# A change to a kernel

A Trainium2 kernel in raw Bass. Each change is traced through the code before it is run; then its result is given, and at the end why.

## The inputs

From the reference program:

~~~python
D_MODEL = 1024
BATCH = 1
SEQ = 256
DEPTH = 2
MIX_WIDTH = D_MODEL // 4
HEAD_DIM = 64
N_BRANCH = 4
A_WIDTH = MIX_WIDTH
A_GROUPS = A_WIDTH // HEAD_DIM
A_GROUP_DIM = A_WIDTH // A_GROUPS
A_CHUNK = 128
B_HEADS = MIX_WIDTH // HEAD_DIM
B_HEAD_DIM = HEAD_DIM
B_ROT_DIM = B_HEAD_DIM // 4
MOBA_BLOCK = 256
MOBA_TOPK = 3
MOBA_QBLK = 32
C_WIDTH = MIX_WIDTH
CONV_WIDTH = 3
D_HEADS = MIX_WIDTH // HEAD_DIM
D_NOPE = 64
D_ROPE = 32
D_V = 64
D_Q_LORA = 192
D_KV_LORA = 128
MLA_QBLK = 128
D_FF = 4 * D_MODEL
ROPE_THETA = 500000.0
NORM_EPS = 1e-6
SPLIT_SIZES = (A_WIDTH, A_WIDTH,
               B_HEADS * B_HEAD_DIM, B_HEADS * B_HEAD_DIM, B_HEADS * B_HEAD_DIM,
               C_WIDTH, C_WIDTH, C_WIDTH,
               D_Q_LORA, D_KV_LORA, D_ROPE,
               N_BRANCH * D_MODEL)
IN_COLS = (2 * A_WIDTH + 3 * B_HEADS * B_HEAD_DIM + 3 * C_WIDTH
           + D_Q_LORA + D_KV_LORA + D_ROPE + N_BRANCH * D_MODEL)
F32 = jnp.float32
def setup_inputs(seed: int = 0) -> dict:
    key = jax.random.key(seed)
    ks = jax.random.split(key, 20)
    L = DEPTH
    def nrm(k, shape, fan_in):
        return jax.random.normal(k, shape, F32) * (fan_in ** -0.5)
    def gain(k, shape):
        return 1.0 + 0.05 * jax.random.normal(k, shape, F32)
    return {
        'x': jax.random.normal(ks[0], (BATCH, SEQ, D_MODEL), F32),
        'g_pre_mix': gain(ks[1], (L, D_MODEL)),
        'w_in': nrm(ks[2], (L, D_MODEL, IN_COLS), D_MODEL),
        'a_ln_g': gain(ks[3], (L, A_WIDTH)),
        'a_ln_b': 0.02 * jax.random.normal(ks[4], (L, A_WIDTH), F32),
        'a_w_s': nrm(ks[5], (L, A_GROUPS, A_CHUNK, A_CHUNK), A_CHUNK),
        'a_b_s': gain(ks[6], (L, A_GROUPS, A_CHUNK)),
        'c_w_conv': nrm(ks[7], (L, CONV_WIDTH, C_WIDTH), CONV_WIDTH),
        'd_q_norm_g': gain(ks[8], (L, D_Q_LORA)),
        'd_w_uq': nrm(ks[9], (L, D_Q_LORA, D_HEADS, D_NOPE + D_ROPE), D_Q_LORA),
        'd_kv_norm_g': gain(ks[10], (L, D_KV_LORA)),
        'd_w_ukv': nrm(ks[11], (L, D_KV_LORA, D_HEADS, D_NOPE + D_V), D_KV_LORA),
        'w_branch': nrm(ks[12], (L, N_BRANCH, MIX_WIDTH, D_MODEL), MIX_WIDTH),
        'w_out': nrm(ks[13], (L, D_MODEL, D_MODEL), D_MODEL),
        'g_post_mix': gain(ks[14], (L, D_MODEL)),
        'g_pre_mlp': gain(ks[15], (L, D_MODEL)),
        'w_mlp_in': nrm(ks[16], (L, D_MODEL, D_FF), D_MODEL),
        'w_mlp_out': nrm(ks[17], (L, D_FF, D_MODEL), D_FF),
        'g_post_mlp': gain(ks[18], (L, D_MODEL)),
    }
def setup_inputs(seed=0):
    import zlib
    import numpy as np
    out = dict(_drawn_inputs(seed))
    spreads = {}
    factors = {'a_ln_g': 3.367, 'a_ln_b': 8.0, 'd_q_norm_g': 8.0, 'd_kv_norm_g': 4.335, 'a_b_s': 2.882}
    for name, (base, spread) in spreads.items():
        noise = np.random.default_rng([zlib.crc32(name.encode()), seed]).standard_normal(out[name].shape)
        drawn = base * np.exp(spread * noise) if base else spread * noise
        out[name] = __import__('jax').numpy.asarray(drawn.astype(out[name].dtype))
    for name, factor in factors.items():
        out[name] = (out[name] * factor).astype(out[name].dtype)
    return out
~~~

## The kernel

This version passes the check below. Parts that the changes do not touch are left out, as marked.

~~~python
from contextlib import ExitStack
import concourse.bass as bass
from concourse import mybir
F32 = mybir.dt.float32
F32R = mybir.dt.float32r
ALU = mybir.AluOpType
ACT = mybir.ActivationFunctionType
P = 128
NORM_EPS = 1e-6
LN_EPS = 1e-5
GELU_CUBE = 0.044715
GELU_SCALE = 0.7978845608028654
B_ROT = 16
D_NOPE, D_ROPE, D_V = 64, 32, 64
Q_LORA, KV_LORA = 192, 128
MASKED = -3.0e38
def hybrid_trunk(nc: bass.Bass, x_in: bass.AP, g_pre_mix: bass.AP, w_in: bass.AP, a_ln_g: bass.AP,
                 a_ln_b: bass.AP, a_w_s: bass.AP, a_b_s: bass.AP, c_w_conv: bass.AP,
                 d_q_norm_g: bass.AP, d_w_uq: bass.AP, d_kv_norm_g: bass.AP, d_w_ukv: bass.AP,
                 w_branch: bass.AP, w_out: bass.AP, g_post_mix: bass.AP, g_pre_mlp: bass.AP,
                 w_mlp_in: bass.AP, w_mlp_out: bass.AP, g_post_mlp: bass.AP,
                 rope_tables: bass.AP, out: bass.AP):
    L, D, _ = w_in.shape
    S = x_in.shape[1]
    T = S // P
    KT = D // P
    MIX = w_branch.shape[2]
    FT = MIX // P
    NB = w_branch.shape[1]
    HEADS, HD = MIX // 64, 64
    FF = w_mlp_in.shape[2]
    A_GROUPS = a_w_s.shape[1]
    D_IN = Q_LORA + KV_LORA + D_ROPE
    QK = D_NOPE + D_ROPE
    assert (T, KT, FT, NB, HEADS, A_GROUPS) == (2, 8, 2, 4, 4, 4)
    COL_AV, COL_C, COL_D = MIX, 5 * MIX, 8 * MIX
    COL_GATE = COL_D + D_IN
    CHUNK = 2048
    FFC = CHUNK // KT
    STEPS = FF // FFC
    C_D, C_FEAT, C_GATE, C_BRANCH, C_OUT, C_MLP = 4, 8, 12, 28, 32, 36
    CHUNKS = C_MLP + 2 * STEPS
    C_IN2, C_LOOP = C_MLP + 2, C_MLP + 4
    RAW, RING = 4, 4
    HALVES = 2 * CHUNKS
    assert CHUNKS % RING == 0 and STEPS % 2 == 0
    CONSTS = 9
    with ExitStack() as ctx:
        def sb(name, shape, dt=F32):
            return ctx.enter_context(nc.sbuf_tensor(name, shape, dt))[:]
        def sem(name):
            return ctx.enter_context(nc.semaphore(name))
        psum = ctx.enter_context(nc.psum_tensor("banks", [P, 8, 512], F32))[:]
# ... lines 54 to 63 left out
        proj = sb("proj", [P, T, 4 * MIX])
# ... lines 65 to 79 left out
        w_uq = th1[:, 704:704 + 2 * HEADS * QK].rearrange("p (k n) -> p k n", k=2)
# ... lines 81 to 89 left out
        a_out = u_tmp
        av2 = sb("av2", [P, T, MIX])
        av_tmp = sb("av_tmp", [P, T, MIX])
        o_sb = av_tmp
        vD = sb("vD", [P, T, HEADS * D_V])
        qTB = sb("qTB", [P, FT, S])
        kTB = sb("kTB", [P, FT, S])
        qTD = sb("qTD", [P, HEADS, S])
        kTD = sb("kTD", [P, HEADS, S])
        cqT = qTD[:, 0:2, :]
        ckvT = qTD[:, 2, :]
        probs = sb("probs", [P, 2, 3 * P])
        probsT = sb("probsT", [P, 2, 3 * P])
# ... lines 103 to 106 left out
        ident = sb("ident", [P, P])
# ... lines 108 to 122 left out
        row_sum = sb("row_sum", [P, 2, T, HEADS])
        inv_sum = sb("inv_sum", [P, 2, T, HEADS])
# ... lines 125 to 151 left out
        ws_masked = sem("ws_masked")
# ... lines 153 to 165 left out
        ln_mv_ready = sem("ln_mv_ready")
        ln_ms_ready = sem("ln_ms_ready")
# ... lines 168 to 195 left out
        a_out_ready = sem("a_out_ready")
        scores_psum = sem("scores_psum")
        scores_masked = sem("scores_masked")
        probs_ready = sem("probs_ready")
        probsT_psum = sem("probsT_psum")
        probsT_copied = sem("probsT_copied")
        attn_psum = sem("attn_psum")
        inv_sum_ready = sem("inv_sum_ready")
        attn_ready = sem("attn_ready")
        attnT_psum = sem("attnT_psum")
        brT_hi_ready = sem("brT_hi_ready")
        brT_lo_ready = sem("brT_lo_ready")
        gate_ready = sem("gate_ready")
# ... lines 209 to 211 left out
        unit_added = sem("unit_added")
# ... lines 213 to 223 left out
        hidden_lo_ready = sem("hidden_lo_ready")
        stored = sem("stored")
        wait_passed = sem("wait_passed")
        SQUARES = [(0, "x", 0, 0)]
        for l in range(L):
            SQUARES += [(l, "x", 0, 1), (l, "y", 0, 0), (l, "x", 1, 0), (l, "y", 0, 1), (l, "x", 1, 1), (l, "y", 1, 0)]
            SQUARES += [(l + 1, "x", 0, 0), (l, "y", 1, 1)] if l + 1 < L else [(l, "y", 1, 1)]
        TAIL = 3
        PROJ_ORDER = ([(g, t) for g in range(2) for t in range(T)], [(g, t) for t in range(T) for g in range(2)])
        ORDER_C, ORDER_A, ORDER_B, ORDER_D = range(4)
        UNITS = [(i, t, h) for i in range(2) for t in range(T) for h in range(2)]
        UNITS += [(i, t, h) for t in range(T) for i in range(2, NB) for h in range(2)]
        FREES_CHUNK = [UNITS.index(u) for u in ((0, 1, 1), (1, 1, 1), (2, 1, 1), (3, 1, 1))]
        UNIT_PSUM = [n for n in range(len(UNITS)) if n not in FREES_CHUNK]
# ... lines 238 to 243 left out
        PAIRS = STEPS // 2 - 2
# ... lines 245 to 250 left out
        def shape_of(c):
            if c < C_D or C_GATE <= c < C_BRANCH:
                return 4, 512
            if c < C_FEAT:
                return 2, D_IN
            if c < C_BRANCH:
                return KT, 256
            if c < C_MLP:
                return 2, D
            return (KT, FFC) if c < C_IN2 or (c % 2 == 0 and c < CHUNKS - 3) else (2, D)
        def size_of(c):
            k, n = shape_of(c)
            return k * n
        def view(buf, c):
            k, n = shape_of(c)
            return buf[:, c % RING, 0:k * n].rearrange("p (k n) -> p k n", k=k)
        def both(c):
            return view(w_hi, c), view(w_lo, c)
        def nth(l, per_layer, i):
            return l * per_layer + i + 1
        def used(l, c):
            return nth(l, CHUNKS, c) + RING
        def split_done(l, c):
            return nth(l, HALVES, 2 * c + 1) + 2 * RING
        def row_half(k, t, h):
            return 4 * k + 2 * t + h
        def hidden_slot(k):
            return 4 if k == STEPS - 1 else 2 * (k % 2)
        def columns(h):
            return slice(h * (D // 2), (h + 1) * (D // 2))
        def apart(eng):
            eng.sem_inc(wait_passed, 1)
# ... lines 283 to 285 left out
            def load(l, c, src, i=0):
                k, n = shape_of(c)
                for h in range(2):
                    q = 2 * c + h
                    sp.wait_ge(lo_ready, nth(l, HALVES, q + 8 * i) + 2 * RING - RAW)
                    if c == C_GATE - 1:
                        apart(sp)
                    dst = raw[:, q % RAW, 0:k * n // 2].rearrange("p (k n) -> p k n", k=k // 2)
                    sp.dma_start(dst, src[:, h * k // 2:(h + 1) * k // 2, :]).then_inc(raw_landed[q % RAW], 16)
# ... lines 295 to 361 left out
        def _(act):
            def split_half(l, c, h, i=0):
                q = 2 * c + h
                act.wait_ge(raw_landed[q % RAW], 16 * (l * (HALVES // RAW) + i * (8 // RAW) + q // RAW + 1))
                if h == 0:
                    act.wait_ge(chunk_used, nth(l, CHUNKS, c + 4 * i))
                n = size_of(c) // 2
                nc.scalar.copy(w_hi[:, c % RING, h * n:(h + 1) * n], raw[:, q % RAW, 0:n]).then_inc(hi_ready, 1)
            def split(l, c, i=0):
                for h in range(2):
                    split_half(l, c, h, i)
            def x_squares(l, k, t):
                for h in range(2):
                    if k == 0:
                        act.wait_ge(x_landed[2 * t + h], 16)
                    act.wait_ge(x_updated, nth(l, 8, row_half(0, t, h)) + (4 if k == 0 else 8))
                    nc.scalar.activation(xn[:, t, columns(h)], x[:, t, columns(h)], ACT.Square,
                                         scale=float(D) ** -0.5, accum_out=ss[:, t, h:h + 1]
                                         ).then_inc(ss_ready, 1)
            def y_square(l, k, t, h):
                if t == T - 1 and h == 1:
                    act.wait_ge(chunk_used, used(l, (C_MLP if k == 0 else CHUNKS) - 1))
                else:
                    act.wait_ge(y_psum, nth(l, 6, 3 * k + 2 * t + h))
                nc.scalar.activation(xn[:, t, columns(h)], psum[:, 2 * t + h, :], ACT.Square,
                                     scale=float(D) ** -0.5, accum_out=ss[:, T + t, h:h + 1]
                                     ).then_inc(ss_ready, 1)
            def xT_evacuate(l, k, t):
                for b in range(2):
                    act.wait_ge(xT_psum, nth(l, 8, row_half(k, t, b)))
                    nc.scalar.copy(xT_hi[:, 4 * b:4 * b + 4, t * P:(t + 1) * P],
                                   psum[:, 4 + 2 * t + b, :].rearrange("p (k n) -> p k n", k=4)
                                   ).then_inc(xT_hi_ready, 1)
            def gate_tanh(l, g, t):
                if t == 0:
                    act.wait_ge(gate_psum, nth(l, 8, g))
                else:
                    act.wait_ge(chunk_used, used(l, C_GATE + 2 * g + 1))
                nc.scalar.activation(gate_v[:, g // 2, 2 * t + g % 2, :], psum[:, 6 + t, :], ACT.Tanh,
                                     scale=0.5).then_inc(gate_ready, 1)
            def merged_hi(l, t):
                for b in range(2):
                    act.wait_ge(mergedT_psum, nth(l, 4, 2 * t + b))
                    nc.scalar.activation(xT_hi[:, 4 * b:4 * b + 4, t * P:(t + 1) * P],
                                         psum[:, 2 + 2 * t + b, :].rearrange("p (k n) -> p k n", k=4),
                                         ACT.Copy, scale=0.5).then_inc(mergedT_hi_ready, 1)
            def head_exp(l, h):
                for t in range(T):
                    act.wait_ge(scores_masked, nth(l, 16, 2 * h + t))
                    part = probs[:, h % 2, 0:P] if t == 0 else probs[:, h % 2, P:3 * P]
                    nc.scalar.activation(part, part, ACT.Exp, bias=neg_max[:, h % 2, t:t + 1], scale=-1.0,
                                         accum_out=row_sum[:, h // 4, t, h % 4:h % 4 + 1]).then_inc(probs_ready, 1)
            def head_copy(l, h):
                act.wait_ge(probsT_psum, nth(l, 8, h))
                nc.scalar.copy(probsT[:, h % 2, :], psum[:, 2, 0:3 * P]).then_inc(probsT_copied, 1)
            def branch_hi(l, i, src):
                nc.scalar.copy(brT_hi[:, FT * i:FT * i + FT, :].rearrange("p f n -> p (f n)"), src
                               ).then_inc(brT_hi_ready, 1)
            def side_step(l, s):
# ... lines 421 to 444 left out
                if s == 10:
# ... lines 446 to 449 left out
                    nc.scalar.activation(cqT[0:Q_LORA - P, 1, :], psum[0:Q_LORA - P, 5, 0:S], ACT.Copy,
                                         scale=vec_cols[0:Q_LORA - P, 7:8]).then_inc(d_latentT_copied, 1)
                if s == 11:
                    for t in range(T):
# ... lines 454 to 482 left out
                if s == 16:
                    act.wait_ge(a_out_ready, nth(l, 1, 0))
                    branch_hi(l, 0, a_out)
                if s in (20, 24):
                    n = (s - 20) // 4
                    act.wait_ge(attnT_psum, nth(l, 2, n))
                    branch_hi(l, (1, 3)[n], psum[:, 4, :])
                if C_GATE < s <= C_BRANCH and (s - C_GATE) % 2 == 0:
                    gate_tanh(l, (s - C_GATE) // 2 - 1, 1)
            def proj_copy(l, g, t):
                if t == 0:
                    act.wait_ge(proj0_psum, nth(l, 2, g))
                else:
                    act.wait_ge(chunk_used, used(l, 2 * g + 1))
                nc.scalar.copy(proj[:, t, 512 * g:512 * g + 512], psum[:, 2 * t + g, :]).then_inc(proj_copied, 1)
            x_squares(0, 0, 0)
            for l in range(L):
# ... lines 500 to 554 left out
                def hidden_copy(t):
                    if t == 0:
                        act.wait_ge(hidden0_psum, nth(l, 1, 0))
                    else:
                        act.wait_ge(chunk_used, used(l, C_MLP + 1))
                    nc.scalar.copy(hidden_rows[:, t, 0:2 * FFC], psum[:, 2 * t, :]).then_inc(hidden_copied, 1)
# ... lines 561 to 565 left out
                def hidden_hi(k, i=0):
                    if k < 2:
                        act.wait_ge(hiddenT_psum, nth(l, 2, k))
                        bank = 1 + 2 * k
                    else:
                        act.wait_ge(chunk_used, used(l, C_MLP + 2 * k - (2 if k == STEPS - 1 else 1) + 4 * i))
                        bank = 4 + k % 2
                    nc.scalar.activation(hidden_relu[:, k % 2, :], psum[:, bank, :], ACT.Relu
                                         ).then_inc(relu_ready, 1)
                    act.wait_ge(relu_ready, nth(l, STEPS, k + 2 * i))
                    nc.scalar.activation(brT_hi[:, hidden_slot(k):hidden_slot(k) + 2, :].rearrange("p f n -> p (f n)"),
                                         hidden_relu[:, k % 2, :], ACT.Square).then_inc(hidden_hi_ready, 1)
# ... lines 578 to 602 left out
        def _(dve):
            v = nc.vector
            def split_half(l, c, h, i=0):
                q = 2 * c + h
                dve.wait_ge(hi_ready, nth(l, HALVES, q + 8 * i))
                n = size_of(c) // 2
                cut = slice(h * n, (h + 1) * n)
                v.tensor_tensor(w_lo[:, c % RING, cut], raw[:, q % RAW, 0:n],
                                w_hi[:, c % RING, cut].bitcast(F32), ALU.subtract).then_inc(lo_ready, 1)
            def split(l, c, i=0):
                for h in range(2):
                    split_half(l, c, h, i)
            def normalise(l, k, t):
                if (l, k) == (0, 0):
                    dve.wait_ge(gain_psum, 2)
                else:
                    dve.wait_ge(gain_pre_landed, 16 * (2 * l + k))
                dve.wait_ge(rstd_ready, SQUARES.index((l, "x", k, t)) + 1)
                for h in range(2):
                    gain = psum[:, 6 + h, :] if (l, k) == (0, 0) else gain_pre[:, columns(h)]
                    v.scalar_tensor_tensor(xn[:, t, columns(h)], x[:, t, columns(h)], rstd[:, t:t + 1],
                                           gain, ALU.mult, ALU.mult).then_inc(xn_ready, 1)
            def xT_evacuate(l, k, t):
                for b in range(2):
                    dve.wait_ge(xT_hi_ready, nth(l, 8, row_half(k, t, b)))
                    cut = slice(t * P, (t + 1) * P)
                    v.tensor_tensor(xT_lo[:, 4 * b:4 * b + 4, cut],
                                    psum[:, 4 + 2 * t + b, :].rearrange("p (k n) -> p k n", k=4),
                                    xT_hi[:, 4 * b:4 * b + 4, cut].bitcast(F32), ALU.subtract
                                    ).then_inc(xT_lo_ready, 1)
            def scale_y(l, k, t, h):
                dve.wait_ge(gain_post_landed, 16 * nth(l, 2, k))
                dve.wait_ge(ss_ready, 2 * SQUARES.index((l, "y", k, t)) + h + 1)
                v.tensor_tensor(xn[:, t, columns(h)], psum[:, 2 * t + h, :], gain_post[:, columns(h)], ALU.mult
                                ).then_inc(y_scaled, 1)
            def residual(l, k, t):
                dve.wait_ge(rstd_ready, SQUARES.index((l, "y", k, t)) + 1)
                for h in range(2):
                    dve.wait_ge(y_scaled, nth(l, 8, row_half(k, t, h)))
                    v.scalar_tensor_tensor(x[:, t, columns(h)], xn[:, t, columns(h)], rstd[:, T + t:T + t + 1],
                                           x[:, t, columns(h)], ALU.mult, ALU.add).then_inc(x_updated, 1)
            def rope(l, x1, x2, cos, sin, shape, products, n, per_layer):
                size = 1
# ... lines 646 to 653 left out
                v.tensor_tensor(tmp[2], x2, cos, ALU.mult)
                v.tensor_tensor(tmp[3], x1, sin, ALU.mult).then_inc(products, 1)
                dve.wait_ge(products, nth(l, per_layer, n))
                return tmp
            def table(offset, half, shape):
                t = tables[:, :, offset:offset + half]
                return t.unsqueeze(2).broadcast_to(shape) if len(shape) == 4 else t
            def head_mask(l, h):
                scale = -(float(HD) ** -0.5 if h < 4 else float(QK) ** -0.5)
                dve.wait_ge(scores_psum, nth(l, 8, h))
                bank = psum[:, h % 2, :]
                apart(dve)
                v.tensor_tensor_reduce(probs[:, h % 2, 0:P], bank[:, 0:P], causal[:, P:2 * P], scale, 3.0e38,
                                       ALU.add, ALU.min, neg_max[:, h % 2, 0:1]).then_inc(scores_masked, 1)
                v.tensor_tensor_reduce(probs[:, h % 2, P:3 * P], bank[:, P:3 * P], causal, scale, 3.0e38,
                                       ALU.add, ALU.min, neg_max[:, h % 2, 1:2]).then_inc(scores_masked, 1)
            def branch_lo(l, i, order, src):
                dve.wait_ge(brT_hi_ready, nth(l, 4, order))
                flat = "p f n -> p (f n)"
                v.tensor_tensor(brT_lo[:, FT * i:FT * i + FT, :].rearrange(flat), src,
                                brT_hi[:, FT * i:FT * i + FT, :].rearrange(flat).bitcast(F32), ALU.subtract
                                ).then_inc(brT_lo_ready, 1)
            def side_step(l, s):
                if s == 4:
                    dve.wait_ge(proj_copied, nth(l, 4, 3))
                    qk = proj[:, :, MIX:3 * MIX].rearrange("p t (h e) -> p t h e", e=HD)
                    h = B_ROT // 2
                    shape = [P, T, 2 * HEADS, h]
# ... lines 682 to 686 left out
                if s == 5:
                    dve.wait_ge(av_squared, nth(l, 1, 0))
                    v.tensor_scalar(av2, av_tmp, GELU_CUBE, 1.0, ALU.mult, ALU.add).then_inc(av_poly, 1)
                    dve.wait_ge(av_poly, nth(l, 1, 0))
                    v.tensor_tensor(av_tmp, av2, proj[:, :, 0:MIX], ALU.mult).then_inc(av_inner, 1)
                if s == 6:
                    dve.wait_ge(av_tanh, nth(l, 1, 0))
# ... lines 694 to 702 left out
                if s == 7:
                    dve.wait_ge(ln_rstd_ready, nth(l, 1, 0))
                    for t in range(T):
                        v.tensor_scalar(av2[:, t, :], av2[:, t, :], ln_mv[:, t, 0:1], ln_rstd[:, t:t + 1],
                                        ALU.subtract, ALU.mult).then_inc(ln_centred, 1)
                    dve.wait_ge(ln_centred, nth(l, 2, 1))
                    dve.wait_ge(side_landed, 16 * nth(l, 14, 13))
                    wide = [P, T, MIX]
                    v.tensor_tensor(av2, av2, ln_g.unsqueeze(1).broadcast_to(wide), ALU.mult).then_inc(ln_scaled, 1)
                    dve.wait_ge(ln_scaled, nth(l, 1, 0))
                    v.tensor_tensor(av2, av2, ln_b.unsqueeze(1).broadcast_to(wide), ALU.add).then_inc(ln_ready, 1)
# ... lines 714 to 721 left out
                if s == 11:
# ... lines 723 to 741 left out
                    dve.wait_ge(conv_tap, nth(l, 3, 2))
                    v.tensor_tensor(conv, conv, banks[0], ALU.mult).then_inc(c_out_ready, 1)
                if s == 12:
                    dve.wait_ge(qkvD_copied, nth(l, 1, 0))
# ... lines 746 to 757 left out
                    v.tensor_tensor(kD[:, :, :, D_NOPE:D_NOPE + h], tmp[0], tmp[1], ALU.subtract)
                    v.tensor_tensor(kD[:, :, :, D_NOPE + h:QK], tmp[2], tmp[3], ALU.add).then_inc(ropeD_ready, 1)
                    dve.wait_ge(u_squared, nth(l, 1, 0))
                    v.tensor_scalar(u2, u_tmp, GELU_CUBE, 1.0, ALU.mult, ALU.add).then_inc(u_poly, 1)
                    dve.wait_ge(u_poly, nth(l, 1, 0))
                    v.tensor_tensor(u_tmp, u2, psum[:, 3, :], ALU.mult).then_inc(u_inner, 1)
                if s == 13:
                    dve.wait_ge(u_tanh, nth(l, 1, 0))
                    v.scalar_tensor_tensor(u2, u_tmp, 1.0, psum[:, 3, :], ALU.add, ALU.mult).then_inc(u_gelu, 1)
                if s == 14:
                    branch_lo(l, 2, ORDER_C, conv.rearrange("p f n -> p (f n)"))
                if 14 <= s < 22:
                    head_mask(l, s - 14)
                if s == 15:
                    dve.wait_ge(sv_psum, nth(l, 1, 0))
                    dve.wait_ge(u_gelu, nth(l, 1, 0))
                    four = [P, FT, T, P]
                    sv = psum[:, 4, :].rearrange("p (f t n) -> p f t n", f=FT, t=T)
                    v.tensor_tensor(a_out.rearrange("p (f t n) -> p f t n", f=FT, t=T), sv,
                                    bias_s.unsqueeze(2).broadcast_to(four), ALU.add).then_inc(sv_biased, 1)
                    dve.wait_ge(sv_biased, nth(l, 1, 0))
                    v.scalar_tensor_tensor(a_out, u2, 0.5, a_out, ALU.mult, ALU.mult).then_inc(a_out_ready, 1)
                if s == 16:
                    branch_lo(l, 0, ORDER_A, a_out)
                if s in (19, 23):
                    n = (s - 19) // 4
                    dve.wait_ge(probs_ready, nth(l, 16, 8 * n + 7))
                    v.reciprocal(inv_sum[:, n], row_sum[:, n]).then_inc(inv_sum_ready, 1)
                    dve.wait_ge(inv_sum_ready, nth(l, 2, n))
                    dve.wait_ge(attn_psum, nth(l, 8, 4 * n + 3))
                    four = [P, T, HEADS, HD]
                    bank = psum[:, (3, 5)[n], :].rearrange("p (t h e) -> p t h e", t=T, h=HEADS)
                    v.tensor_tensor(o_sb.rearrange("p t (h e) -> p t h e", h=HEADS), bank,
                                    inv_sum[:, n].unsqueeze(3).broadcast_to(four), ALU.mult
                                    ).then_inc(attn_ready, 1)
                if s in (20, 24):
                    n = (s - 20) // 4
                    branch_lo(l, (1, 3)[n], (ORDER_B, ORDER_D)[n], psum[:, 4, :])
            def gate_unit(l, n):
                i, t, h = UNITS[n]
                if n in FREES_CHUNK:
                    dve.wait_ge(chunk_used, used(l, C_BRANCH + i))
                else:
                    dve.wait_ge(unit_psum, nth(l, 12, UNIT_PSUM.index(n)))
                if n == 0:
                    dve.wait_ge(gate_ready, nth(l, 16, 15))
                gate = gate_v[:, i, 2 * t + h, :]
                v.scalar_tensor_tensor(merged[:, 2 * t + h, :] if i == 0 else gate, gate, 1.0,
                                       psum[:, 4 + n % 4, :], ALU.add, ALU.mult).then_inc(unit_gated, 1)
            def add_last(l, t, h):
                dve.wait_ge(unit_gated, nth(l, 16, UNITS.index((3, t, h))))
                dve.wait_ge(unit_added, nth(l, 8, 4 + 2 * t + h))
                j = 2 * t + h
                v.tensor_tensor(merged[:, j, :], merged[:, j, :], gate_v[:, 3, j, :], ALU.add
                                ).then_inc(merged_ready, 1)
            def merged_lo(l, t):
                for b in range(2):
                    dve.wait_ge(mergedT_hi_ready, nth(l, 4, 2 * t + b))
                    cut = slice(t * P, (t + 1) * P)
                    v.scalar_tensor_tensor(xT_lo[:, 4 * b:4 * b + 4, cut],
                                           psum[:, 2 + 2 * t + b, :].rearrange("p (k n) -> p k n", k=4), 0.5,
                                           xT_hi[:, 4 * b:4 * b + 4, cut].bitcast(F32),
                                           ALU.mult, ALU.subtract).then_inc(mergedT_lo_ready, 1)
            v.memset(start_mark[:, 0:1], 0.0).then_inc(lo_ready, 2 * RING)
            v.memset(start_mark[:, 1:2], 0.0).then_inc(chunk_used, RING)
# ... lines 823 to 940 left out
        def _(pool):
            g = nc.gpsimd
            sp_tables = rope_tables.rearrange("(t p) n -> p t n", p=P)
            g.memset(ident, 0.0).then_inc(consts_ready, 1)
            g.memset(causal, 0.0).then_inc(consts_ready, 1)
            g.memset(minus_half, -0.5).then_inc(consts_ready, 1)
# ... lines 947 to 949 left out
            g.memset(ln_eps, 4 * LN_EPS).then_inc(consts_ready, 1)
            pool.wait_ge(consts_ready, 7)
            g.affine_select(out=ident, in_=ident, compare_op=ALU.not_equal, fill=1.0, base=0,
                            pattern=[[-1, P]], channel_multiplier=1).then_inc(consts_ready, 1)
            g.affine_select(out=causal[:, P:2 * P], in_=causal[:, P:2 * P], compare_op=ALU.is_ge, fill=MASKED,
                            base=0, pattern=[[-1, P]], channel_multiplier=1).then_inc(consts_ready, 1)
            def inverse_rms(n):
                _, which, _, t = SQUARES[n]
                row = t if which == "x" else T + t
                pool.wait_ge(ss_ready, 2 * n + 1)
                g.tensor_tensor(ms[:, row, 0:1], ss[:, row, 0:1], norm_eps[:, 0:1], ALU.add).then_inc(ms_ready, 1)
                pool.wait_ge(ms_ready, 2 * n + 1)
                pool.wait_ge(ss_ready, 2 * n + 2)
                g.tensor_tensor(ms[:, row, 1:2], ms[:, row, 0:1], ss[:, row, 1:2], ALU.add).then_inc(ms_ready, 1)
                pool.wait_ge(ms_ready, 2 * n + 2)
                g.tensor_tensor(rstd[:, row:row + 1], ms[:, row, 1:2], minus_half[:, 0:1], ALU.pow
                                ).then_inc(rstd_ready, 1)
            pool.dma_start(tables, sp_tables).then_inc(tables_landed, 16)
            for l in range(L):
                for n in range(0 if l == 0 else 8 * l + 1, 8 * l + 2):
                    inverse_rms(n)
                pool.wait_ge(side_landed, 16 * nth(l, 14, 13))
                apart(pool)
                g.affine_select(out=w_s, in_=w_s, compare_op=ALU.is_ge, fill=0.0, base=0,
                                pattern=[[0, A_GROUPS], [-1, P]], channel_multiplier=1).then_inc(ws_masked, 1)
                pool.wait_ge(ln_mv_ready, nth(l, 2, 1))
                g.tensor_tensor(ln_ms, ln_mv[:, :, 1], ln_eps, ALU.add).then_inc(ln_ms_ready, 1)
                pool.wait_ge(ln_ms_ready, nth(l, 1, 0))
                g.tensor_tensor(ln_rstd, ln_ms, minus_half[:, 0:T], ALU.pow).then_inc(ln_rstd_ready, 1)
                pool.wait_ge(ssD_ready, nth(l, 4, 3))
                g.tensor_tensor(msD.rearrange("p n t -> p (n t)"), ssD.rearrange("p n t -> p (n t)"), norm_eps,
                                ALU.add).then_inc(msD_ready, 1)
                pool.wait_ge(msD_ready, nth(l, 1, 0))
                g.tensor_tensor(rstdD.rearrange("p n t -> p (n t)"), msD.rearrange("p n t -> p (n t)"),
                                minus_half, ALU.pow).then_inc(rstdD_ready, 1)
                for i in range(1, NB - 1):
                    for j in range(4):
                        pool.wait_ge(unit_gated, nth(l, 16, UNITS.index((i, j // 2, j % 2))))
                        if i > 1:
                            pool.wait_ge(unit_added, nth(l, 8, 4 * (i - 2) + j))
                        g.tensor_tensor(merged[:, j, :], merged[:, j, :], gate_v[:, i, j, :], ALU.add
                                        ).then_inc(unit_added, 1)
                for n in range(8 * l + 2, min(8 * l + 9, 8 * L)):
                    inverse_rms(n)
        @block.tensor
        def _(pe):
            def product(dst, lhs, rhs, first, last):
                (l_hi, l_lo), (r_hi, r_lo) = lhs, rhs
                nc.tensor.matmul(dst, l_hi, r_hi, start=first, stop=False)
                nc.tensor.matmul(dst, l_hi, r_lo, start=False, stop=False)
                return nc.tensor.matmul(dst, l_lo, r_hi, start=False, stop=last)
            def wait_chunk(l, c, i=0):
                pe.wait_ge(lo_ready, split_done(l, c + 4 * i))
            def transpose_x(l, k, t):
                for b in range(2):
                    pe.wait_ge(xn_ready, nth(l, 8, row_half(k, t, b)))
                    for j in range(4):
                        kt = 4 * b + j
                        last = nc.tensor.transpose(psum[:, 4 + 2 * t + b, j * P:(j + 1) * P],
                                                   xn[:, t, kt * P:(kt + 1) * P], ident)
                    last.then_inc(xT_psum, 1)
            def transpose_merged(l, t):
                for b in range(2):
                    pe.wait_ge(merged_ready, nth(l, 4, 2 * t + b))
                    for j in range(4):
                        last = nc.tensor.transpose(psum[:, 2 + 2 * t + b, j * P:(j + 1) * P],
                                                   merged[:, 2 * t + b, j * P:(j + 1) * P], ident)
                    last.then_inc(mergedT_psum, 1)
            def xT(kt, cut=slice(0, S)):
                return xT_hi[:, kt, cut], xT_lo[:, kt, cut]
            def tokens(t):
                return slice(t * P, (t + 1) * P)
            def feature_major(l, c, bank, f=None):
                hi, lo = both(c)
                for f in range(2) if f is None else (f,):
                    cut = slice(f * P, (f + 1) * P)
                    for kt in range(KT):
                        last = product(psum[:, bank, f * S:(f + 1) * S], (hi[:, kt, cut], lo[:, kt, cut]), xT(kt),
                                       kt == 0, kt == KT - 1)
                return last
            def keep_warm(n):
                for _ in range(n):
                    nc.tensor.transpose(psum[:, 3, 0:P], ident, ident)
            def hidden_transposes(l, t):
                pe.wait_ge(hidden_copied, nth(l, 2, t))
                for k in range(2):
                    for f in range(2):
                        last = nc.tensor.transpose(psum[:, 1 + 2 * k, f * S + t * P:f * S + (t + 1) * P],
                                                   hidden_rows[:, t, k * FFC + f * P:k * FFC + (f + 1) * P], ident)
                    if t == 1:
                        last.then_inc(hiddenT_psum, 1)
            def head_scores(l, h):
                n = h % 4
                if h < 4:
                    part = slice(64 * (n % 2), 64 * (n % 2) + 64)
                    q, k = qTB[part, n // 2, :], kTB[part, n // 2, :]
                else:
                    q, k = qTD[0:QK, n, :], kTD[0:QK, n, :]
                if h == 0:
                    pe.wait_ge(qkTB_copied, nth(l, 2, 1))
                    pe.wait_ge(c_out_ready, nth(l, 1, 0))
                if h == 4:
                    pe.wait_ge(qkTD_copied, nth(l, 4, 3))
                if h >= 2:
                    pe.wait_ge(scores_masked, nth(l, 16, 2 * (h - 2) + 1))
                nc.tensor.matmul(psum[:, h % 2, 0:P], q[:, 0:P], k[:, 0:P], start=True, stop=True)
                nc.tensor.matmul(psum[:, h % 2, P:3 * P], q[:, P:S], k, start=True, stop=True
                                 ).then_inc(scores_psum, 1)
            def head_transpose(l, h):
                pe.wait_ge(probs_ready, nth(l, 16, 2 * h + 1))
                if h >= 1:
                    pe.wait_ge(probsT_copied, nth(l, 8, h - 1))
                for b in range(3):
                    last = nc.tensor.transpose(psum[:, 2, b * P:(b + 1) * P], probs[:, h % 2, b * P:(b + 1) * P],
                                               ident)
                last.then_inc(probsT_psum, 1)
            def head_values(l, h):
                pe.wait_ge(probsT_copied, nth(l, 8, h))
                if h == 0:
                    pe.wait_ge(u_gelu, nth(l, 1, 0))
                if h == 4:
                    pe.wait_ge(qkTD_copied, nth(l, 4, 3))
                n = h % 4
                v = [proj[:, t, 3 * MIX + HD * n:3 * MIX + HD * n + HD] if h < 4 else
                     vD[:, t, D_V * n:D_V * n + D_V] for t in range(T)]
                bank, pT = psum[:, (3, 5)[h // 4], :], probsT[:, h % 2, :]
                nc.tensor.matmul(bank[:, HD * n:HD * n + HD], pT[:, 0:P], v[0], start=True, stop=True)
                o = MIX + HD * n
                nc.tensor.matmul(bank[:, o:o + HD], pT[:, P:2 * P], v[0], start=True, stop=False)
                nc.tensor.matmul(bank[:, o:o + HD], pT[:, 2 * P:3 * P], v[1], start=False, stop=True
                                 ).then_inc(attn_psum, 1)
            def side_after(l, c):
                if c == 3:
                    pe.wait_ge(side_landed, 16 * nth(l, 14, 13))
                    apart(pe)
                    nc.tensor.transpose(psum[:, 6, 0:9], vec_rows, ident[0:9, 0:9]).then_inc(vec_psum, 1)
                    pe.wait_ge(ws_masked, nth(l, 1, 0))
                    for g in range(A_GROUPS):
                        last = nc.tensor.transpose(psum[:, 7, g * P:(g + 1) * P], w_s[:, g, :], ident)
# ... lines 1089 to 1109 left out
                if c == 10:
                    pe.wait_ge(d_latentT_copied, nth(l, 1, 0))
                    pe.wait_ge(qkTB_copied, nth(l, 2, 1))
                    rest = slice(0, Q_LORA - P)
                    for t in range(T):
                        dst = psum[:, 4 + t, 0:HEADS * QK]
                        nc.tensor.matmul(dst, cqT[:, 0, tokens(t)], w_uq[:, 0, :], start=True, stop=False)
                        nc.tensor.matmul(dst, cqT[rest, 1, tokens(t)], w_uq[rest, 1, :], start=False, stop=True
                                         ).then_inc(qD_psum, 1)
                    for t in range(T):
                        nc.tensor.matmul(psum[:, 6 + t, :], ckvT[:, tokens(t)], w_ukv, start=True, stop=True
# ... lines 1121 to 1141 left out
                            last = nc.tensor.matmul(psum[part, 4, o:o + P], av2[:, t, 64 * g:64 * g + 64],
                                                    w_sT[:, g, :], start=True, stop=True)
                    last.then_inc(sv_psum, 1)
                if 13 <= c < 21:
                    head_scores(l, c - 13)
                if 14 <= c < 22:
                    head_transpose(l, c - 14)
                if 15 <= c < 23:
                    head_values(l, c - 15)
                if c in (19, 23):
                    n = (c - 19) // 4
                    pe.wait_ge(attn_ready, nth(l, 2, n))
                    if n == 0:
                        pe.wait_ge(a_out_ready, nth(l, 1, 0))
                    else:
                        pe.wait_ge(brT_lo_ready, nth(l, 4, ORDER_B))
                    for f in range(FT):
                        for t in range(T):
                            last = nc.tensor.transpose(psum[:, 4, f * S + t * P:f * S + (t + 1) * P],
                                                       o_sb[:, t, f * P:(f + 1) * P], ident)
                    last.then_inc(attnT_psum, 1)
            pe.wait_ge(consts_ready, CONSTS)
            for l in range(L):
                if l == 0:
# ... lines 1166 to 1239 left out
                def output(l, c, t, h):
                    hi, lo = both(c)
                    for j in range(2):
                        kt = 2 * (c - C_OUT) + j
                        last = product(psum[:, 2 * t + h, :], xT(kt, tokens(t)),
                                       (hi[:, j, columns(h)], lo[:, j, columns(h)]), kt == 0, kt == KT - 1)
                    return last
# ... lines 1247 to 1282 left out
                def mlp_in(k, c, i=0, f=None):
                    wait_chunk(l, c, i)
                    return feature_major(l, c, 4 + k % 2, f)
# ... lines 1286 to 1321 left out
_INS = ['x', 'g_pre_mix', 'w_in', 'a_ln_g', 'a_ln_b', 'a_w_s', 'a_b_s', 'c_w_conv', 'd_q_norm_g', 'd_w_uq',
        'd_kv_norm_g', 'd_w_ukv', 'w_branch', 'w_out', 'g_post_mix', 'g_pre_mlp', 'w_mlp_in', 'w_mlp_out',
        'g_post_mlp']
ROPE_THETA = 500000.0
def _rope_tables(seq):
    import numpy as np
    parts = []
    for dim in (B_ROT, D_ROPE):
        exponent = np.arange(0, dim, 2, dtype=np.float32) / np.float32(dim)
        inv = np.float32(1.0) / np.power(np.float64(ROPE_THETA), exponent).astype(np.float32)
        angle = np.arange(seq, dtype=np.float32)[:, None] * inv[None, :]
        parts += [np.cos(angle.astype(np.float64)), np.sin(angle.astype(np.float64))]
    return np.concatenate(parts, axis=1).astype(np.float32)
def kernel(**inputs):
# ... lines 1336 to 1342 left out
    for name, a in [(n, inputs[n]) for n in _INS] + [('rope_tables', _rope_tables(shape[1]))]:
        a = _np.ascontiguousarray(a)
        arrays[f"in_{name}_dram"] = a
        args.append(nc.dram_tensor(f"in_{name}_dram", a.shape, _mybir.dt.from_np(a.dtype), kind="ExternalInput").ap())
    args.append(nc.dram_tensor("out_0_dram", shape, F32, kind="ExternalOutput").ap())
# ... lines 1348 to 1351 left out
~~~

## The check

Each version is built for the chip and then run in the instruction-level simulator with its race detector on. The run must end, and the outputs must be finite and agree with the reference within bounds. A version can fail by a data race, a semaphore race, a deadlock, NaN or inf, wrong values, a read of memory that it has not written, or a refusal by the build. The simulator fills memory that was never written with NaN and refuses most reads of bytes that still belong to an earlier tile. The race detector takes semaphore waits and drains, with what follows from them, as order. Queue order serves between TensorE's matmuls and transposes, except in the row-tile case below; on another engine it does not order a compute instruction's write after an earlier compute instruction's read, whatever the distance. It also counts as data races, when nothing orders them, two engines on one PSUM bank and 32-partition quadrant, reads included; two matmuls from different row tiles of one tiling mode into one bank and quadrant; and two Pool instructions in which different Q7 cores both read or both write the same 16 partitions, the cores being counted from each operand's start partition. A wait on an engine's compute instruction covers its earlier compute instructions. Most reads of SBUF or PSUM bytes last written under another tensor's name are refused, padding included.

## Change 1, to the kernel above

~~~diff
--- before.py
+++ after.py
@@ -90,7 +90,6 @@
         a_out = u_tmp
         av2 = sb("av2", [P, T, MIX])
         av_tmp = sb("av_tmp", [P, T, MIX])
-        o_sb = av_tmp
         vD = sb("vD", [P, T, HEADS * D_V])
         qTB = sb("qTB", [P, FT, S])
         kTB = sb("kTB", [P, FT, S])
@@ -201,8 +200,7 @@
         probsT_copied = sem("probsT_copied")
         attn_psum = sem("attn_psum")
         inv_sum_ready = sem("inv_sum_ready")
-        attn_ready = sem("attn_ready")
-        attnT_psum = sem("attnT_psum")
+        probs_normed = sem("probs_normed")
         brT_hi_ready = sem("brT_hi_ready")
         brT_lo_ready = sem("brT_lo_ready")
         gate_ready = sem("gate_ready")
@@ -224,6 +222,8 @@
         hidden_lo_ready = sem("hidden_lo_ready")
         stored = sem("stored")
         wait_passed = sem("wait_passed")
+        latent_padded = sem("latent_padded")
+        w_uq_padded = sem("w_uq_padded")
         SQUARES = [(0, "x", 0, 0)]
         for l in range(L):
             SQUARES += [(l, "x", 0, 1), (l, "y", 0, 0), (l, "x", 1, 0), (l, "y", 0, 1), (l, "x", 1, 1), (l, "y", 1, 0)]
@@ -483,10 +483,10 @@
                 if s == 16:
                     act.wait_ge(a_out_ready, nth(l, 1, 0))
                     branch_hi(l, 0, a_out)
-                if s in (20, 24):
-                    n = (s - 20) // 4
-                    act.wait_ge(attnT_psum, nth(l, 2, n))
-                    branch_hi(l, (1, 3)[n], psum[:, 4, :])
+                if s in (19, 23):
+                    n = (s - 19) // 4
+                    act.wait_ge(attn_psum, nth(l, 4, 2 * n + 1))
+                    branch_hi(l, (1, 3)[n], psum[:, (3, 5)[n], :])
                 if C_GATE < s <= C_BRANCH and (s - C_GATE) % 2 == 0:
                     gate_tanh(l, (s - C_GATE) // 2 - 1, 1)
             def proj_copy(l, g, t):
@@ -667,6 +667,15 @@
                                        ALU.add, ALU.min, neg_max[:, h % 2, 0:1]).then_inc(scores_masked, 1)
                 v.tensor_tensor_reduce(probs[:, h % 2, P:3 * P], bank[:, P:3 * P], causal, scale, 3.0e38,
                                        ALU.add, ALU.min, neg_max[:, h % 2, 1:2]).then_inc(scores_masked, 1)
+            def head_normalise(l, h):
+                dve.wait_ge(probs_ready, nth(l, 16, 2 * h + 1))
+                n = h % 4
+                v.reciprocal(inv_sum[:, h // 4, :, n], row_sum[:, h // 4, :, n]).then_inc(inv_sum_ready, 1)
+                dve.wait_ge(inv_sum_ready, nth(l, 8, h))
+                for t in range(T):
+                    part = probs[:, h % 2, 0:P] if t == 0 else probs[:, h % 2, P:3 * P]
+                    v.tensor_scalar(part, part, inv_sum[:, h // 4, t, n:n + 1], None, ALU.mult
+                                    ).then_inc(probs_normed, 1)
             def branch_lo(l, i, order, src):
                 dve.wait_ge(brT_hi_ready, nth(l, 4, order))
                 flat = "p f n -> p (f n)"
@@ -768,6 +777,7 @@
                     branch_lo(l, 2, ORDER_C, conv.rearrange("p f n -> p (f n)"))
                 if 14 <= s < 22:
                     head_mask(l, s - 14)
+                    head_normalise(l, s - 14)
                 if s == 15:
                     dve.wait_ge(sv_psum, nth(l, 1, 0))
                     dve.wait_ge(u_gelu, nth(l, 1, 0))
@@ -781,18 +791,7 @@
                     branch_lo(l, 0, ORDER_A, a_out)
                 if s in (19, 23):
                     n = (s - 19) // 4
-                    dve.wait_ge(probs_ready, nth(l, 16, 8 * n + 7))
-                    v.reciprocal(inv_sum[:, n], row_sum[:, n]).then_inc(inv_sum_ready, 1)
-                    dve.wait_ge(inv_sum_ready, nth(l, 2, n))
-                    dve.wait_ge(attn_psum, nth(l, 8, 4 * n + 3))
-                    four = [P, T, HEADS, HD]
-                    bank = psum[:, (3, 5)[n], :].rearrange("p (t h e) -> p t h e", t=T, h=HEADS)
-                    v.tensor_tensor(o_sb.rearrange("p t (h e) -> p t h e", h=HEADS), bank,
-                                    inv_sum[:, n].unsqueeze(3).broadcast_to(four), ALU.mult
-                                    ).then_inc(attn_ready, 1)
-                if s in (20, 24):
-                    n = (s - 20) // 4
-                    branch_lo(l, (1, 3)[n], (ORDER_B, ORDER_D)[n], psum[:, 4, :])
+                    branch_lo(l, (1, 3)[n], (ORDER_B, ORDER_D)[n], psum[:, (3, 5)[n], :])
             def gate_unit(l, n):
                 i, t, h = UNITS[n]
                 if n in FREES_CHUNK:
@@ -972,6 +971,13 @@
                 apart(pool)
                 g.affine_select(out=w_s, in_=w_s, compare_op=ALU.is_ge, fill=0.0, base=0,
                                 pattern=[[0, A_GROUPS], [-1, P]], channel_multiplier=1).then_inc(ws_masked, 1)
+                if l > 0:
+                    pool.wait_ge(unit_added, nth(l - 1, 8, 7))
+                pool.wait_ge(ws_masked, nth(l, 1, 0))
+                g.memset(w_uq[Q_LORA - P:P, 1, :], 0.0).then_inc(w_uq_padded, 1)
+                if l == 0:
+                    pool.wait_ge(w_uq_padded, 1)
+                    g.memset(cqT[Q_LORA - P:P, 1, :], 0.0).then_inc(latent_padded, 1)
                 pool.wait_ge(ln_mv_ready, nth(l, 2, 1))
                 g.tensor_tensor(ln_ms, ln_mv[:, :, 1], ln_eps, ALU.add).then_inc(ln_ms_ready, 1)
                 pool.wait_ge(ln_ms_ready, nth(l, 1, 0))
@@ -1038,46 +1044,49 @@
                                                    hidden_rows[:, t, k * FFC + f * P:k * FFC + (f + 1) * P], ident)
                     if t == 1:
                         last.then_inc(hiddenT_psum, 1)
-            def head_scores(l, h):
-                n = h % 4
-                if h < 4:
-                    part = slice(64 * (n % 2), 64 * (n % 2) + 64)
-                    q, k = qTB[part, n // 2, :], kTB[part, n // 2, :]
-                else:
-                    q, k = qTD[0:QK, n, :], kTD[0:QK, n, :]
-                if h == 0:
+            def pair_scores(l, p):
+                if p == 0:
                     pe.wait_ge(qkTB_copied, nth(l, 2, 1))
                     pe.wait_ge(c_out_ready, nth(l, 1, 0))
-                if h == 4:
+                if p == 2:
                     pe.wait_ge(qkTD_copied, nth(l, 4, 3))
-                if h >= 2:
-                    pe.wait_ge(scores_masked, nth(l, 16, 2 * (h - 2) + 1))
-                nc.tensor.matmul(psum[:, h % 2, 0:P], q[:, 0:P], k[:, 0:P], start=True, stop=True)
-                nc.tensor.matmul(psum[:, h % 2, P:3 * P], q[:, P:S], k, start=True, stop=True
-                                 ).then_inc(scores_psum, 1)
+                if p >= 1:
+                    pe.wait_ge(scores_masked, nth(l, 16, 4 * p - 1))
+                heads = []
+                for h in (2 * p, 2 * p + 1):
+                    n = h % 4
+                    part = slice(64 * (n % 2), 64 * (n % 2) + 64)
+                    heads.append((qTB[part, n // 2, :], kTB[part, n // 2, :]) if h < 4 else
+                                 (qTD[0:QK, n, :], kTD[0:QK, n, :]))
+                for h, (q, k) in enumerate(heads):
+                    nc.tensor.matmul(psum[:, h, 0:P], q[:, 0:P], k[:, 0:P], start=True, stop=True)
+                for h, (q, k) in enumerate(heads):
+                    nc.tensor.matmul(psum[:, h, P:3 * P], q[:, P:S], k, start=True, stop=True
+                                     ).then_inc(scores_psum, 1)
             def head_transpose(l, h):
-                pe.wait_ge(probs_ready, nth(l, 16, 2 * h + 1))
+                pe.wait_ge(probs_normed, nth(l, 16, 2 * h + 1))
                 if h >= 1:
                     pe.wait_ge(probsT_copied, nth(l, 8, h - 1))
                 for b in range(3):
                     last = nc.tensor.transpose(psum[:, 2, b * P:(b + 1) * P], probs[:, h % 2, b * P:(b + 1) * P],
                                                ident)
                 last.then_inc(probsT_psum, 1)
-            def head_values(l, h):
-                pe.wait_ge(probsT_copied, nth(l, 8, h))
-                if h == 0:
+            def pair_values(l, p):
+                pe.wait_ge(probsT_copied, nth(l, 8, 2 * p + 1))
+                if p == 0:
                     pe.wait_ge(u_gelu, nth(l, 1, 0))
-                if h == 4:
+                if p == 2:
                     pe.wait_ge(qkTD_copied, nth(l, 4, 3))
-                n = h % 4
-                v = [proj[:, t, 3 * MIX + HD * n:3 * MIX + HD * n + HD] if h < 4 else
-                     vD[:, t, D_V * n:D_V * n + D_V] for t in range(T)]
-                bank, pT = psum[:, (3, 5)[h // 4], :], probsT[:, h % 2, :]
-                nc.tensor.matmul(bank[:, HD * n:HD * n + HD], pT[:, 0:P], v[0], start=True, stop=True)
-                o = MIX + HD * n
-                nc.tensor.matmul(bank[:, o:o + HD], pT[:, P:2 * P], v[0], start=True, stop=False)
-                nc.tensor.matmul(bank[:, o:o + HD], pT[:, 2 * P:3 * P], v[1], start=False, stop=True
-                                 ).then_inc(attn_psum, 1)
+                f = p % 2
+                bank = psum[:, (3, 5)[p // 2], f * S:(f + 1) * S]
+                for t in range(T):
+                    for h in range(2):
+                        n = 2 * f + h
+                        v = (proj[:, t, 3 * MIX + HD * n:3 * MIX + HD * n + HD] if p < 2 else
+                             vD[:, t, D_V * n:D_V * n + D_V])
+                        last = nc.tensor.matmul(bank[64 * h:64 * h + 64, t * P:S], v, probsT[:, h, 2 * t * P:(2 + t) * P],
+                                                start=t == 0, stop=t == 1)
+                last.then_inc(attn_psum, 1)
             def side_after(l, c):
                 if c == 3:
                     pe.wait_ge(side_landed, 16 * nth(l, 14, 13))
@@ -1110,11 +1119,12 @@
                 if c == 10:
                     pe.wait_ge(d_latentT_copied, nth(l, 1, 0))
                     pe.wait_ge(qkTB_copied, nth(l, 2, 1))
-                    rest = slice(0, Q_LORA - P)
+                    pe.wait_ge(w_uq_padded, nth(l, 1, 0))
+                    pe.wait_ge(latent_padded, 1)
                     for t in range(T):
                         dst = psum[:, 4 + t, 0:HEADS * QK]
                         nc.tensor.matmul(dst, cqT[:, 0, tokens(t)], w_uq[:, 0, :], start=True, stop=False)
-                        nc.tensor.matmul(dst, cqT[rest, 1, tokens(t)], w_uq[rest, 1, :], start=False, stop=True
+                        nc.tensor.matmul(dst, cqT[:, 1, tokens(t)], w_uq[:, 1, :], start=False, stop=True
                                          ).then_inc(qD_psum, 1)
                     for t in range(T):
                         nc.tensor.matmul(psum[:, 6 + t, :], ckvT[:, tokens(t)], w_ukv, start=True, stop=True
@@ -1142,24 +1152,12 @@
                             last = nc.tensor.matmul(psum[part, 4, o:o + P], av2[:, t, 64 * g:64 * g + 64],
                                                     w_sT[:, g, :], start=True, stop=True)
                     last.then_inc(sv_psum, 1)
-                if 13 <= c < 21:
-                    head_scores(l, c - 13)
+                if c in (16, 18, 20, 22):
+                    pair_values(l, (c - 16) // 2)
                 if 14 <= c < 22:
                     head_transpose(l, c - 14)
-                if 15 <= c < 23:
-                    head_values(l, c - 15)
-                if c in (19, 23):
-                    n = (c - 19) // 4
-                    pe.wait_ge(attn_ready, nth(l, 2, n))
-                    if n == 0:
-                        pe.wait_ge(a_out_ready, nth(l, 1, 0))
-                    else:
-                        pe.wait_ge(brT_lo_ready, nth(l, 4, ORDER_B))
-                    for f in range(FT):
-                        for t in range(T):
-                            last = nc.tensor.transpose(psum[:, 4, f * S + t * P:f * S + (t + 1) * P],
-                                                       o_sb[:, t, f * P:(f + 1) * P], ident)
-                    last.then_inc(attnT_psum, 1)
+                if c in (13, 15, 17, 19):
+                    pair_scores(l, (c - 13) // 2)
             pe.wait_ge(consts_ready, CONSTS)
             for l in range(L):
                 if l == 0:
~~~

### Trace

1. The hunks in order.
- The alias `o_sb` goes.
- `attn_ready` and `attnT_psum` go; `probs_normed` comes.
- `latent_padded` and `w_uq_padded` come.
- ScalarE `branch_hi` moves to s = 19, 23, waits on `attn_psum` at 4 per layer, and reads banks 3 and 5.
- VectorE gains `head_normalise`: reciprocal, then in-place scaling of `probs`.
- `head_normalise(l, s - 14)` follows `head_mask`.
- VectorE at s = 19, 23 keeps only `branch_lo` on banks 3 and 5.
- Pool zeroes `w_uq[64:128, 1, :]` every layer and `cqT[64:128, 1, :]` in layer 0.
- TensorE gains `pair_scores` (banks 0, 1) and `pair_values` (banks 3, 5); `head_transpose` waits on `probs_normed`.
- The matmul at c = 10 contracts 128 partitions.
- `side_after` runs values, transpose, scores; the bank 4 transposes and their waits go.

2. Does the new order of waits close a cycle? Layer 0, TensorE: c = 13 scores of heads 0, 1 (`scores_psum` 2). c = 14 transpose 0 needs `probs_normed` 2, from VectorE s = 14, which needs `probs_ready` 2. c = 15 transpose 1 needs `probs_normed` 4 (VectorE s = 15), then `pair_scores(1)` needs `nth(0, 16, 3)` = 4 on `scores_masked`, met at s = 15. c = 16 `pair_values(0)` needs `probsT_copied` 2. c = 18 raises `attn_psum` to 2, which ScalarE s = 19 awaits; c = 22 raises it to 4 for s = 23. VectorE s = 19 normalises head 5, then waits for `brT_hi_ready` 3 from ScalarE s = 19. The printed waits show no cycle. The calls of `head_exp`, `head_copy` and `side_step` are left out, so their interleaving with the weight splits is not settled here.

3. Is `probs` overwritten while TensorE still reads it? `head_mask(h)` writes `probs[:, h % 2]` after `scores_psum` reaches h + 1. For h = 2 that count is 3, raised by `pair_scores(1)`, issued at c = 15 after transposes 0 and 1. A wait on a TensorE instruction covers its earlier ones. For h = 7 the count 8 comes at c = 19, after transpose 5. The slot is free in each case.

4. Is `probsT` overwritten early? `head_copy(2)` writes slot 0 after `probsT_psum` 3. Transpose 2 is issued at c = 16 after `pair_values(0)`, since values now stand first. `head_copy(7)` follows transpose 7 at c = 21, after `pair_values(2)` at c = 20. Bank 2 is guarded by `pe.wait_ge(probsT_copied, nth(l, 8, h - 1))`.

5. `head_normalise`. `probs_ready` 2h + 2 covers both `Exp` parts and both `row_sum` entries. `inv_sum_ready` now counts 8 per layer, matching `nth(l, 8, h)`. The scaling reads `inv_sum` only after that wait. A later reciprocal on the same entry comes a layer later, behind `scores_psum`, which follows the transposes that waited on `probs_normed`. `probs_normed` counts 16 per layer.

6. Score banks and row tiles. For p < 2, head 2p uses partitions 0–63 into bank 0 and head 2p + 1 uses 64–127 into bank 1, so each row tile keeps its own bank. `scores_masked` 4p means both earlier heads have been read out of banks 0 and 1.

7. Accumulation in `pair_values`. `probsT` holds (k0, q0), (k0, q1), (k1, q1). At t = 0 the moving operand is `[0:256]` into columns 0–255 of the half. At t = 1 it is `[256:384]` into columns 128–255. The Trainium skill, PSUM — Partial Sum Buffer, states that a first matmul clears bits over the whole bank but only in the quadrants it writes, and leaves data alone. h = 0 writes quadrants 0–1 and h = 1 writes 2–3, so neither clears the other's open group. Pair f = 1 clears bits under f = 0, whose group is already finished. The layout is feature 128f + 64h + e on partitions, token on columns, as `brT_hi` expects.

8. Banks 3 and 5 between engines. ScalarE reads bank 3 after `attn_psum` 2, with no later attention write into it. VectorE reads after `brT_hi_ready`. The removed block took the waits on `attn_ready`, `a_out_ready` and `brT_lo_ready` at `ORDER_B`. They guarded `o_sb` and bank 4, which attention no longer writes. The gate units write banks 4–7 later; their TensorE waits are left out.

9. The Pool memsets. Both start at partition 64 and are held apart by `pool.wait_ge(ws_masked, ...)` and `pool.wait_ge(w_uq_padded, 1)`. The next Pool instruction, on `ln_ms`, has no wait on the memset but touches other tensors. `w_uq` is a view of `th1`, whose declaration is left out, as is the load of `w_uq`. The wait on `side_landed` 14·16 per layer precedes the memset. At s = 10 ScalarE writes `cqT[0:64, 1, :]`, disjoint from `cqT[64:128, 1, :]`. TensorE waits on both new semaphores before c = 10.

10. Are the padded rows zero in layer 0? Both operands hold zeros on partitions 64–127, so the extra contraction adds 0·0 and reads only written bytes.

11. Are they harmless in layer 1? `cqT = qTD[:, 0:2, :]`, so `cqT[64:128, 1, :]` is `qTD[64:128, 1, :]`. Scores read `qTD[0:QK, n, :]`, so layer 0 later wrote partitions 64–95 of head 1 with finite rope values; 96–127 keep the zeros or finite copies. The tensor name is the same. `w_uq[64:128, 1, :]` is zeroed again in layer 1, awaited by `nth(1, 1, 0)` = 2, so each product is finite·0 = 0. The earlier write to `qTD` is covered through `qkTD_copied` in layer 0.

12. Does the layer 1 memset overwrite live data in `th1`? It follows `unit_added` 8, already implied by Pool's own waits, and `side_landed` of layer 1, whose loads fill `w_uq` in the same region. What else `th1` aliases is in left-out lines; the gate units (3, 1, 0) and (3, 1, 1) are not covered by `unit_added`, but the `side_landed` wait stands after loads into the neighbouring partitions. No printed line shows a conflict.

13. Numbers. Dividing by the row sum before the product with v is the same arithmetic up to fp32 rounding; each row sum is at least 1.

14. Forecast. No printed line gives a certain fault. The riskiest new access is the 128-partition read `cqT[:, 1, tokens(t)]` against `w_uq[:, 1, :]`, closed by `pe.wait_ge(w_uq_padded, nth(l, 1, 0))` and `pe.wait_ge(latent_padded, 1)`. The remaining risks lie in unseen lines: a cycle through the ScalarE step order, then a race on `th1` or bank 5. A pass is expected.

Verdict before the run: it passes the check (chance of passing: 66 in 100).

### Result

The version failed with a data race.

~~~text
RaceCondition: Serialization hazard (Pool instruction with Q7 core 0 writing SBUF partitions 64-79 then Pool instruction with Q7 core 4 writing SBUF partitions 64-79): the earlier instruction is Pool instruction #24 and engine Pool is only synchronized with Pool instructions through #23 when the current instruction issues; two Q7 cores both reading, or both writing, the same 16 SBUF partitions at the same time can corrupt data and hang the Pool engine (seen on trn2 hardware). Make the Pool engine wait for the earlier instruction's completion before it issues the current one.
Earlier instruction:
I-2759 :  PL Memset wait:S[w_uq_padded]>=1 out=[dt.float32@qTD_set+65792:[[1024, 64], [1, 256]]] mode=Const constant=0  update:S[latent_padded]++1
Current instruction:
I-2761 :  PL TensorTensor wait:S[ln_mv_ready]>=2 out=[dt.float32@ln_ms_set:[[2, 128], [1, 2]]] in=[dt.float32@ln_mv_set+1:[[4, 128], [2, 2]], dt.float32@ln_eps_set:[[2, 128], [1, 2]]] op=AluOpType.add  update:S[ln_ms_ready]++1
~~~

## Trying a fix

The earlier instruction is the layer 0 memset of `cqT[Q_LORA - P:P, 1, :]`. Its operand starts at partition 64, so Q7 core 0 writes partitions 64–79. The current instruction writes `ln_ms` from partition 0, so core 4 writes those partitions. It waits only for `ln_mv_ready`, and Pool is synchronized through #23, the `w_uq` memset; the cqT memset is #24. Different tensors do not help, since the hazard is over partitions, which step 9 missed. Change 1 introduced both memsets. Layer 1 has the same slip: it skips the cqT memset, so the `w_uq` memset, also from partition 64, stands directly before `ln_ms`. The repair must make Pool wait for its last memset in each layer. The place before `ln_ms` covers both, leaving the padding intact.

~~~diff
--- before.py
+++ after.py
@@ -979,4 +979,6 @@
                     pool.wait_ge(w_uq_padded, 1)
                     g.memset(cqT[Q_LORA - P:P, 1, :], 0.0).then_inc(latent_padded, 1)
+                pool.wait_ge(w_uq_padded, nth(l, 1, 0))
+                pool.wait_ge(latent_padded, 1)
                 pool.wait_ge(ln_mv_ready, nth(l, 2, 1))
                 g.tensor_tensor(ln_ms, ln_mv[:, :, 1], ln_eps, ALU.add).then_inc(ln_ms_ready, 1)
~~~

In layer 0 `latent_padded` at 1 covers #24; in layer 1 `w_uq_padded` at 2 covers that layer's only memset. Both counts come from Pool instructions already issued, so the waits add no cycle, and no space total changes. What the first fault may have hidden weighs more: the scores of two row tiles raising `scores_psum` in close succession, the layer 1 memset in `th1`, and the reuse of bank 5, which likely rests on left-out waits. Chance of passing: 77 in 100.

The patched version passed the check.

The pass confirms that the two added waits close the reported pair, in the simulator only, not on a chip. The patch cures the fault and keeps the padding; the overlap of a layer's last memset with `ln_ms` is given up. Layer 1 was not tested alone. "The repair must make Pool wait" is too strong: anything that leaves no two cores on those partitions would do.

## Why change 1 failed

The check's text gives the rule: two unordered Pool instructions race when different Q7 cores both read or both write the same 16 partitions, cores being counted from each operand's start partition. Before the change `ln_ms` followed the `affine_select` on `w_s`, likely from partition 0, so the cores matched.

On trn2 such a meeting has been seen to corrupt data and hang the engine; whether it happens depends on timing.

The trace in hindsight. Step 9 stood on the faulty pair and dismissed it: "The next Pool instruction, on `ln_ms`, has no wait on the memset but touches other tensors." It assumed that Pool instructions conflict only over shared bytes. The step had already noted "Both start at partition 64", which was enough to count the cores. The waits before each memset, with none after the last, showed the gap.

Step 14 ranked the 128-partition read as the riskiest access; the patched version keeps that read and passes. Its "No printed line gives a certain fault" and its forecast of a pass fall with step 9, since the unordered Pool pair stands in the printed diff.

To carry over. When a change adds a Pool instruction whose operand starts at a partition other than 0, count the Q7 cores from each operand's start partition for the Pool instructions before and after it, in every loop trip. Where different cores both read or both write the same 16 partitions, look for a wait that orders the later one after the earlier one's completion, directly or through other instructions, even when the tensors differ.
